# A change to a kernel

A Trainium2 kernel in Tile. Each change is traced through the code before it is run; then its result is given, and at the end why.

## The inputs

From the reference program:

~~~python
D_MODEL = 1024
BATCH = 1
SEQ = 1024
DEPTH = 1
DEC_BATCH = 1
DEC_SEQ = 64
PAST_LEN = 128
CHUNK = 64
EPS = 1e-6
ROPE_THETA = 10000.0
N_HEADS_A = 8
N_KV_A = 2
GROUP_A = N_HEADS_A // N_KV_A
HD_A = 64
D_ATT_A = N_HEADS_A * HD_A
D_KV_A = N_KV_A * HD_A
N_IDX_HEADS = 8
D_IDX = 32
D_QIDX = N_IDX_HEADS * D_IDX
IDX_SCALE = (N_IDX_HEADS * D_IDX) ** -0.5
TOPK_MAX = 256
Q_BLOCK = 128
POOL_WINDOWS = (2, 4, 8, 16)
N_POOL_GROUPS = 4
POOL_GROUP = 128
D_POOL = N_POOL_GROUPS * POOL_GROUP
POOL_HIST = 15
N_MEM = 256
N_HEADS_M = 4
HD_M = 128
D_MEM_ATT = N_HEADS_M * HD_M
N_BRANCH = 3
D_FF = -(-(8 * D_MODEL) // (3 * 256)) * 256
IN_WIDTHS = (D_ATT_A, D_KV_A, D_KV_A, D_QIDX, D_IDX, N_IDX_HEADS, D_POOL, D_MEM_ATT, N_BRANCH * D_MODEL)
D_IN = D_ATT_A + 2 * D_KV_A + D_QIDX + D_IDX + N_IDX_HEADS + D_POOL + D_MEM_ATT + N_BRANCH * D_MODEL
kernel_name = 'hybrid_dsa_pool_memory_streaming_step'
_drawn_inputs = setup_inputs
def setup_inputs(seed: int = 0) -> dict:
    key = jax.random.key(seed)
    ks = jax.random.split(key, 32)
    f32 = jnp.float32
    L = DEPTH
    def nrm(k, shape, scale):
        return jax.random.normal(k, shape, f32) * scale
    def gain(k, shape):
        return 1.0 + 0.1 * jax.random.normal(k, shape, f32)
    return {
        'x_prompt': nrm(ks[0], (BATCH, SEQ, D_MODEL), 1.0),
        'x_sample': nrm(ks[1], (DEC_BATCH, DEC_SEQ, D_MODEL), 1.0),
        'mem_prompt': nrm(ks[2], (BATCH, N_MEM, D_MODEL), 1.0),
        'cache_a_k': nrm(ks[3], (L, DEC_BATCH, PAST_LEN, N_KV_A, HD_A), 1.0),
        'cache_a_v': nrm(ks[4], (L, DEC_BATCH, PAST_LEN, N_KV_A, HD_A), 1.0),
        'cache_idx_k': nrm(ks[5], (L, DEC_BATCH, PAST_LEN, D_IDX), 1.0),
        'cache_pool': nrm(ks[6], (L, DEC_BATCH, POOL_HIST, D_POOL), 1.0),
        'cache_mem_k': nrm(ks[7], (L, DEC_BATCH, N_MEM, N_HEADS_M, HD_M), 1.0),
        'cache_mem_v': nrm(ks[8], (L, DEC_BATCH, N_MEM, N_HEADS_M, HD_M), 1.0),
        'g_mix': gain(ks[9], (L, D_MODEL)),
        'w_in': nrm(ks[10], (L, D_MODEL, D_IN), D_MODEL ** -0.5),
        'g_qa': gain(ks[11], (L, HD_A)),
        'g_ka': gain(ks[12], (L, HD_A)),
        'g_kidx': gain(ks[13], (L, D_IDX)),
        'g_qm': gain(ks[14], (L, HD_M)),
        'g_mem': gain(ks[15], (L, D_MODEL)),
        'w_mem_kv': nrm(ks[16], (L, D_MODEL, 2 * D_MEM_ATT), D_MODEL ** -0.5),
        'g_km': gain(ks[17], (L, HD_M)),
        'w_pool': nrm(ks[18], (L, N_POOL_GROUPS, POOL_GROUP, POOL_GROUP), POOL_GROUP ** -0.5),
        's_pool': gain(ks[19], (L, D_POOL)),
        'w_oa': nrm(ks[20], (L, D_ATT_A, D_MODEL), D_ATT_A ** -0.5),
        'w_ob': nrm(ks[21], (L, D_POOL, D_MODEL), D_POOL ** -0.5),
        'w_om': nrm(ks[22], (L, D_MEM_ATT, D_MODEL), D_MEM_ATT ** -0.5),
        'w_out': nrm(ks[23], (L, D_MODEL, D_MODEL), D_MODEL ** -0.5),
        'g_ffn': gain(ks[24], (L, D_MODEL)),
        'w_gate': nrm(ks[25], (L, D_MODEL, D_FF), D_MODEL ** -0.5),
        'w_up': nrm(ks[26], (L, D_MODEL, D_FF), D_MODEL ** -0.5),
        'w_down': nrm(ks[27], (L, D_FF, D_MODEL), D_FF ** -0.5),
    }
def setup_inputs(seed=0):
    import zlib
    import numpy as np
    out = dict(_drawn_inputs(seed))
    spreads = {}
    factors = {'g_qa': 4.926, 'g_qm': 8.0}
    for name, (base, spread) in spreads.items():
        noise = np.random.default_rng([zlib.crc32(name.encode()), seed]).standard_normal(out[name].shape)
        drawn = base * np.exp(spread * noise) if base else spread * noise
        out[name] = jnp.asarray(drawn.astype(out[name].dtype))
    for name, factor in factors.items():
        out[name] = (out[name] * factor).astype(out[name].dtype)
    return out
~~~

## The kernel

This version passes the check below. Parts that the changes do not touch are left out, as marked.

~~~python
from contextlib import ExitStack
import concourse.bass as bass
import concourse.tile as tile
from concourse import mybir
from concourse._compat import with_exitstack
from concourse.masks import make_identity
F32 = mybir.dt.float32
F32R = mybir.dt.float32r
AF = mybir.ActivationFunctionType
OP = mybir.AluOpType
AX = mybir.AxisListType
PSUM = bass.MemoryType.PSUM
DRAM = bass.MemoryType.DRAM
D = 1024
KT = D // 128
SEQ = 1024
DEC = 64
PAST = 128
T = SEQ + DEC
NB = 9
TS = [(b * 128, min(128, T - b * 128)) for b in range(NB)]
# ... lines 22 to 26 left out
HA, HDA = 8, 64
# ... lines 28 to 40 left out
def encoder_step(ctx: ExitStack, tc: tile.TileContext, a: dict, o: list):
    nc = tc.nc
    V, A, G, PE, SP = nc.vector, nc.scalar, nc.gpsimd, nc.tensor, nc.sync
# ... lines 44 to 46 left out
    dram = ctx.enter_context(tc.tile_pool(name="dram", bufs=1, space=DRAM))
# ... lines 48 to 60 left out
        SP.dma_start(dst, bass.AP(tensor=src.tensor, offset=src.offset + off, ap=[[0, 128], [1, n]]))
# ... lines 62 to 80 left out
    def split_tiles():
        return [wl.tile([128, 1024], F32R, name=nm, tag=nm, bufs=2) for nm in ("whi", "wlo")]
    def wblock(src, shape, raw=None, hl_=None):
        n = 1
        for s in shape:
            n *= s
        letters = "abc"[:len(shape)]
        pat = f"p ({' '.join(letters)}) -> p {' '.join(letters)}"
        kw = {l: s for l, s in zip(letters, shape)}
        raw = (raw_tile() if raw is None else raw)[:, :n]
        hi, lo = [t[:, :n] for t in (hl_ or split_tiles())]
        SP.dma_start(raw.rearrange(pat, **kw), src)
        round_hi(hi, raw)
        lo_of(lo, raw, hi)
        return hi.rearrange(pat, **kw), lo.rearrange(pat, **kw)
    last_mm = [None]
    def matmul3(ps, pairs):
        n = len(pairs) * 3
        i = 0
        for lh, ll, rh, rl in pairs:
            for l, r in ((lh, rh), (lh, rl), (ll, rh)):
                last_mm[0] = PE.matmul(ps, l, r, start=i == 0, stop=i == n - 1).ins
                i += 1
# ... lines 104 to 106 left out
    def transpose_split(src, n, hi, lo):
        for g in range(0, KT, 4):
# ... lines 109 to 119 left out
        rstd(r[:n], ss[:n], 1.0 / D)
        V.scalar_tensor_tensor(h[:n], xt[:n], r[:n], g[:n], op0=OP.mult, op1=OP.mult)
        return h
    def rope(pool, out, src, n, heads, hd, C, S):
        half = hd // 2
        sz = heads * hd
        t1 = pool.tile([128, 288], F32, name="rope1", tag="rope1", bufs=1)[:n, :sz].rearrange("p (h d) -> p h d", h=heads)
        t2 = pool.tile([128, 288], F32, name="rope2", tag="rope2", bufs=1)[:n, :sz].rearrange("p (h d) -> p h d", h=heads)
        V.tensor_tensor(t1, src, C[:n, None, :].to_broadcast([n, heads, hd]), op=OP.mult)
        V.tensor_tensor(t2[:, :, :half], src[:, :, half:], S[:n, None, :half].to_broadcast([n, heads, half]), op=OP.mult)
        V.tensor_tensor(t2[:, :, half:], src[:, :, :half], S[:n, None, half:].to_broadcast([n, heads, half]), op=OP.mult)
        V.tensor_tensor(out, t1, t2, op=OP.add)
    def token_major(w, b, n_out):
        t0, n = TS[b]
        ps = mm()[:n, :n_out]
        matmul3(ps, [(hh[:, k, t0:t0 + n], hl[:, k, t0:t0 + n], w[0][:, k], w[1][:, k]) for k in range(KT)])
        return ps
    def tm_weights(pool, src, n, bufs=1):
        hi = pool.tile([128, KT, n], F32R, name="tmhi", tag="tmhi", bufs=bufs)
        lo = pool.tile([128, KT, n], F32R, name="tmlo", tag="tmlo", bufs=bufs)
        step = 1024 // n
        for k0 in range(0, KT, step):
            k1 = min(KT, k0 + step)
            raw = wp.tile([128, 1024], F32, name="raw", tag="raw", bufs=3)[:, :(k1 - k0) * n]
            raw = raw.rearrange("p (k j) -> p k j", j=n)
            SP.dma_start(raw, src[:, k0:k1])
            round_hi(hi[:, k0:k1], raw)
            lo_of(lo[:, k0:k1], raw, hi[:, k0:k1])
        return hi, lo
    def chunks_of(n):
        return [(0, n)] if n <= 512 else [(0, n // 2), (n // 2, n // 2)]
    def bank_view(ps, n):
        c = chunks_of(n)
        return ps.rearrange("p (c x) -> p c x", x=512)[:, :len(c), :c[0][1]]
    def as_view(t, n):
        return t.rearrange("p (c x) -> p c x", x=chunks_of(n)[0][1])
    side_m = dram.tile([KT, 2, 128, T], F32, name="side_m")
    side_a = dram.tile([KT, 2, 128, T], F32, name="side_a")
    gate_b = dram.tile([KT, 128, T], F32, name="gate_b")
    q_t = dram.tile([NB, 128, HA, 128], F32, name="q_t")
    q_m = dram.tile([T, 512], F32, name="q_m")
    k_t = dram.tile([128, 2, 2, SEQ + PAST + DEC], F32, name="k_t")
# ... lines 162 to 167 stand in the diff
        return wp.tile([128, 1024], F32, name="raw", tag="raw", bufs=3)
    def head_norm(pool, ps, n, heads, hd, out):
        junk = pool.tile([128, 128], F32, name="hjunk", tag="hjunk", bufs=1)
        ss = pool.tile([128, heads], F32, name="hss", tag="hss", bufs=2)
        for h in range(heads):
            A.activation(junk[:n, :hd], ps[:, h * hd:(h + 1) * hd], AF.Square, accum_out=ss[:n, h:h + 1])
        r = pool.tile([128, heads], F32, name="hr", tag="hr", bufs=2)
        rstd(r[:n], ss[:n], 1.0 / hd)
        pv = ps.rearrange("p (h d) -> p h d", h=heads)
        V.tensor_tensor(out, pv, r[:n, :, None].to_broadcast([n, heads, hd]), op=OP.mult)
    def gate_block(w, xh_, xl_, ps):
        matmul3(ps, [(w[0][:, k], w[1][:, k], xh_[:, k], xl_[:, k]) for k in range(KT)])
    sel_c = tc.tile_pool(name="sel", bufs=1, side="right")
    sel = sel_c.__enter__()
    nkey = [128 * (b + 1) for b in range(8)] + [PAST + DEC]
    score = [sel.tile([128, nkey[b]], F32, name=f"score{b}") for b in range(NB)]
    hpool_c = tc.tile_pool(name="hpool", bufs=1, side="right")
    fil = hpool = hpool_c.__enter__()
    hh = hpool.tile([128, KT, T], F32R, name="hh")
    hl = hpool.tile([128, KT, T], F32R, name="hl")
    def fraw():
        return fil.tile([128, 1024], F32, name="fraw", tag="fraw", bufs=1)
    def fgate(f):
        return wblock(a["w_gates"][f], (KT, 128), fraw())
    def fps(cn):
        return psum[0].tile([128, 512], F32, name="fl", tag="fl", bufs=n_fl[0])[:, :cn]
    def fsig(w, c0, cn):
        ps = fps(cn)
        gate_block(w, hh[:, :, c0:c0 + cn], hl[:, :, c0:c0 + cn], ps)
        sg = fil.tile([128, 384], F32, name="fsg", tag="fsg", bufs=FSG)[:, :cn]
        A.activation(sg, ps, AF.Tanh, scale=0.5)
        return sg
    first = []
    ip_c = tc.tile_pool(name="idx", bufs=1)
    ip = ip_c.__enter__()
    with tc.tile_pool(name="xphase", bufs=1) as xp:
        gmix = xp.tile([128, D], F32, name="gmix")
        for b in range(NB):
            t0, n = TS[b]
            xt = xp.tile([128, D], F32, name="xt", tag="xt", bufs=2) if b % 2 else raw_tile()
            SP.dma_start(xt[:n], xrows(b))
            if b == 0:
# ... lines 210 to 216 left out
            transpose_split(xt, n, hh[:, :, t0:t0 + n], hl[:, :, t0:t0 + n])
# ... lines 218 to 223 left out
    if True:
# ... lines 225 to 231 left out
        kstack = ip.tile([128, SEQ + PAST + DEC], F32R, name="kstack")
# ... lines 233 to 242 left out
        stack_key(ck, 128, SEQ)
# ... lines 244 to 260 left out
        def idx_trans(b, qr, wv):
            t0, n = TS[b]
            stack_key(qr[:n, 8], n, t0 if b < 8 else SEQ + PAST)
# ... lines 264 to 277 left out
        def idx_scores(b, qt, wv):
            n = TS[b][1]
            nk = nkey[b]
            k0 = 0 if b < 8 else SEQ
# ... lines 282 to 301 left out
    with tc.tile_pool(name="mem", bufs=1) as mp:
# ... lines 303 to 306 left out
        mh = mp.tile([128, KT, 256], F32R, name="mh")
        ml = mp.tile([128, KT, 256], F32R, name="ml")
        for i in range(2):
            xt = raw_tile()
# ... lines 311 to 313 left out
        for c in range(4):
            w = tm_weights(mp, a["w_mem_kv"][c], 256)
            for i in range(2):
                ts = slice(i * 128, (i + 1) * 128)
                ps = mm()[:, :256]
                matmul3(ps, [(mh[:, k, ts], ml[:, k, ts], w[0][:, k], w[1][:, k]) for k in range(KT)])
# ... lines 320 to 322 left out
                if c < 2:
                    head_norm(mp, ps, 128, 2, 128, kv)
                    V.tensor_tensor(kv, kv, gkm[:, None, :].to_broadcast([128, 2, 128]), op=OP.mult)
                    SP.dma_start(o[6][ts, cs], kf)
                    SP.dma_start(mem_k[ts, cs], kf)
                else:
                    A.copy(kf, ps)
                    SP.dma_start(o[7][ts, cs], kf)
                    SP.dma_start(mem_v[ts, cs], kf)
    bp_c = tc.tile_pool(name="bmix", bufs=1)
    bp = bp_c.__enter__()
    bh = bp.tile([128, 4, T], F32R, name="bh")
    bl = bp.tile([128, 4, T], F32R, name="bl")
    if True:
        W0 = 15 + SEQ + 15
# ... lines 338 to 342 left out
        with tc.tile_pool(name="pool", bufs=1) as pp:
            fix = pp.tile([128, 4, 16], F32, name="fix")
            SP.dma_start(fix, bass.AP(tensor=a["fix"].tensor, offset=a["fix"].offset, ap=[[0, 128], [16, 4], [1, 16]]))
            hist = raw_tile()
# ... lines 347 to 352 left out
            pwr = raw_tile()[:, :512]
# ... lines 354 to 356 left out
            def pooled(g, ph, pl):
                for c0, cn in CH:
                    c1 = c0 + cn
                    ps = mm()[:, :cn]
                    matmul3(ps, [(pwh[:, g], pwl[:, g], ph[:, c0:c1], pl[:, c0:c1])])
                    A.activation(bh[:, g, c0:c1], ps, AF.Copy, scale=spool_c[:, g:g + 1])
                    V.scalar_tensor_tensor(bl[:, g, c0:c1], ps, spool_c[:, g:g + 1], bh[:, g, c0:c1].bitcast(F32),
                                           op0=OP.mult, op1=OP.subtract)
            wait = []
            for g, win in enumerate(WINDOWS):
                wts = [pp.tile([128, 1024], F32R, name=nm, tag=nm, bufs=1) for nm in ("uhi", "ulo")]
                wh, wlo = wblock(a["w_ub"][g], (KT, 128), None, wts)
                e = pp.tile([128, E_], F32, name="e", tag="e", bufs=1)
                V.memset(e[:, 0:15], 0.0)
                G.tensor_scalar(e[:, 15 + SEQ:W0], hc[:, g], 1.0, 1.0, op0=OP.mult, op1=OP.mult)
                for c0, cn in CH:
                    ps = mm()
                    gate_block((wh, wlo), hh[:, :, c0:c0 + cn], hl[:, :, c0:c0 + cn], ps[:, :cn])
                    m = min(cn, SEQ - c0)
# ... lines 376 to 381 left out
                PE.transpose(ps[:15, 0:128], e[:, SEQ:SEQ + 15], ident)
# ... lines 383 to 395 left out
                ph = phl.tile([128, T], F32R, name="ph", tag="ph", bufs=1)
                pl = phl.tile([128, T], F32R, name="pl", tag="pl", bufs=1)
                for d0, d1, s0 in ((0, SEQ, 15), (SEQ, T, W0)):
# ... lines 399 to 402 left out
    with tc.tile_pool(name="qm", bufs=1) as tp:
# ... lines 404 to 414 left out
    with tc.tile_pool(name="qa", bufs=1) as qp:
# ... lines 416 to 469 left out
        vc = raw_tile()[:, :128]
        SP.dma_start(vc, a["cache_a_v"])
        keep_v(vc.rearrange("p (k d) -> p k d", k=2), 128, SEQ)
        kc = raw_tile()[:, :128]
        SP.dma_start(kc, a["cache_a_k"])
        last = (key_split(kc.rearrange("p (k d) -> p k d", k=2), 128), 128, keys_to(SEQ, 128))
        tables("g_ka")
        w = tm_weights(qp, a["w_kv"], 256)
        for b in range(NB):
            t0, n = TS[b]
            ps = token_major(w, b, 256)
            kn = qp.tile([128, 4, HDA], F32, name="qn", tag="qn", bufs=2)[:, :2]
            head_norm(qp, ps[:, :128], n, 2, HDA, kn[:n])
            kr = qp.tile([128, 4, HDA], F32, name="qr", tag="qr", bufs=2)
            rope(qp, kr[:n, :2], kn[:n], n, 2, HDA, cosa[:, b], sina[:, b])
            A.copy(kr[:n, 2:].rearrange("p h d -> p (h d)"), ps[:, 128:])
            kf = kr[:n, :2].rearrange("p h d -> p (h d)")
            vf = kr[:n, 2:].rearrange("p h d -> p (h d)")
            SP.dma_start(o[2][t0:t0 + n] if b < 8 else o[8], kf)
            SP.dma_start(o[3][t0:t0 + n] if b < 8 else o[9], vf)
            kd = key_split(kr[:n, :2], n)
            four_t(*last)
            c0 = t0 if b < 8 else SEQ + PAST
            keep_v(kr[:n, 2:], n, c0)
            last = (kd, n, keys_to(c0, n))
        four_t(*last)
    def fill_gate(base, dst, f0=0, f1=KT):
        for f in range(f0, f1):
            w = fgate(base + f)
            for c0, cn in CH:
                A.dma_start(dst[f, :, c0:c0 + cn], fsig(w, c0, cn))
    def fill_ob():
        for f in range(KT):
            if f % 2 == 0:
                ow = wblock(a["w_ob"][f:f + 2].rearrange("f p k j -> p f k j"), (2, 4, 128), fraw())
            for c0, cn in CH:
                c1 = c0 + cn
                pt = fil.tile([128, 384], F32, name="fpt", tag="fpt", bufs=3)[:, :cn]
                SP.dma_start(pt, gate_b[f, :, c0:c1])
                ps = fps(cn)
                matmul3(ps, [(ow[0][:, f % 2, k], ow[1][:, f % 2, k], bh[:, k, c0:c1], bl[:, k, c0:c1]) for k in range(4)])
                V.scalar_tensor_tensor(pt, pt, 1.0, ps, op0=OP.add, op1=OP.mult)
                SP.dma_start(side_m[f, 1, :, c0:c1], pt)
    om_w = {}
    def merge_bufs(src, f, c0, c1):
        t = gp.tile([128, 2, 384], F32, name="gt", tag="gt", bufs=4)[:, :, :c1 - c0]
# ... lines 516 to 529 stand in the diff
    for c0, cn in CH:
        for f, w in enumerate(first):
            A.dma_start(gate_b[f, :, c0:c0 + cn], fsig(w, c0, cn))
    fill_gate(8, gate_b, 2, 8)
    fill_gate(16, side_m[:, 0], 0, 8)
    fill_ob()
    MS = 128 ** -0.5
    if True:
        moh, mol = bh, bl
        gp_c = tc.tile_pool(name="gp", bufs=1)
        gp = gp_c.__enter__()
        with tc.tile_pool(name="matw", bufs=1) as mp:
            def mem_softmax(ps, n):
                pv = ps[:n].rearrange("p (h m) -> p h m", h=2)
                mx = mp.tile([128, 2], F32, name="mx", tag="mx", bufs=3)[:n]
                V.tensor_reduce(mx, pv, axis=AX.X, op=OP.max)
                V.tensor_scalar(mx, mx, -MS, None, op0=OP.mult)
                ex = mp.tile([128, 2, 256], F32, name="ex", tag="ex", bufs=2)[:n]
                sm = mp.tile([128, 2], F32, name="sm", tag="sm", bufs=3)[:n]
                for h in range(2):
                    A.activation(ex[:, h], pv[:, h], AF.Exp, bias=mx[:, h:h + 1], scale=MS, accum_out=sm[:, h:h + 1])
                V.reciprocal(sm, sm)
                for h in range(2):
                    G.tensor_scalar(ex[:, h], ex[:, h], sm[:, h:h + 1], 0.5, op0=OP.mult, op1=OP.mult)
                return ex
            def probs_t(ex, n):
                pt = mm()
                for j in range(4):
                    PE.transpose(pt[:, j * 128:j * 128 + n], ex[:, j // 2, (j % 2) * 128:(j % 2) * 128 + 128], ident[:n, :n])
                return pt.rearrange("p (j t) -> p j t", j=4)[:, :, :n]
            def mem_tiles(ksrc, vsrc, half):
                cs = slice(half * 256, half * 256 + 256)
                kc = raw_tile()[:, :512].rearrange("p (i c) -> p i c", i=2)
                SP.dma_start(kc, ksrc[:, cs].rearrange("(i p) c -> p i c", p=128))
                vc = raw_tile()[:, :512].rearrange("p (i c) -> p i c", i=2)
                SP.dma_start(vc, vsrc[:, cs].rearrange("(i p) c -> p i c", p=128))
                pt = mm()
                for h in range(2):
                    for i in range(2):
                        PE.transpose(pt[:, h * 256 + i * 128:h * 256 + i * 128 + 128], kc[:, i, h * 128:(h + 1) * 128], ident)
                return pt, vc
            def queries(t0, n, half):
                qn = mp.tile([128, 256], F32, name="qn", tag="qn", bufs=2)[:n]
                SP.dma_start(qn, q_m[t0:t0 + n, half * 256:half * 256 + 256])
                ps = mm()
# ... lines 575 to 580 stand in the diff
            def gates_between(lag=2):
                while gates and (not lag or (KT * 3 - len(gates)) * 11 // 12 <= len(steps) - 1):
                    f, (c0, cn) = gates.pop(0)
                    if c0 == 0:
                        gate_w[:] = fgate(f)
                    with tc.issue_after(steps[max(0, len(steps) - 1 - lag)]):
                        A.dma_start(side_a[f, 0, :, c0:c0 + cn], fsig(gate_w, c0, cn))
            for half in range(2):
                hs2 = slice(2 * half, 2 * half + 2)
                pt, vc = mem_tiles(mem_k, mem_v, half)
                kh = mp.tile([128, 512], F32R, name="kh", tag="kh", bufs=1)
                kl = mp.tile([128, 512], F32R, name="kl", tag="kl", bufs=1)
                A.copy(kh, pt)
                lo_of(kl, pt, kh)
                vh = mp.tile([128, 2, 256], F32R, name="vh", tag="vh", bufs=1)
                vl = mp.tile([128, 2, 256], F32R, name="vl", tag="vl", bufs=1)
                A.copy(vh, vc)
                lo_of(vl, vc, vh)
                def query_of(t):
                    ps = queries(t * 128, 128, half)
                    qh = mp.tile([128, 256], F32R, name="qh", tag="qh", bufs=2)
                    ql = mp.tile([128, 256], F32R, name="ql", tag="ql", bufs=2)
                    A.activation(qh, ps, AF.Copy, scale=gqm_c)
                    V.scalar_tensor_tensor(ql, ps, gqm_c, qh.bitcast(F32), op0=OP.mult, op1=OP.subtract)
                    return qh, ql
                def probs_of(qh, ql):
                    lg = mm()
                    for h in range(2):
                        hs = slice(h * 128, (h + 1) * 128)
                        ms = slice(h * 256, (h + 1) * 256)
                        matmul3(lg[:, ms], [(qh[:, hs], ql[:, hs], kh[:, ms], kl[:, ms])])
                    return mem_softmax(lg, 128)
                def values_of(t, ex, pp_):
                    i = t % 2
                    if i == 0:
                        pp_[:] = [mp.tile([128, 4, 256], F32R, name="ph", tag="ph", bufs=1),
                                  mp.tile([128, 4, 256], F32R, name="pl", tag="pl", bufs=1)]
                    ph, pl = pp_
                    js = slice(i * 128, (i + 1) * 128)
                    pt = probs_t(ex, 128)
                    A.copy(ph[:, :, js], pt)
                    lo_of(pl[:, :, js], pt, ph[:, :, js])
                    if i == 0:
                        return
                    ps = mm()
                    for h in range(2):
                        hs = slice(h * 128, (h + 1) * 128)
                        matmul3(ps[:, h * 256:(h + 1) * 256],
                                [(vh[:, i, hs], vl[:, i, hs], ph[:, h * 2 + i], pl[:, h * 2 + i]) for i in range(2)])
                    pv = ps.rearrange("p (h t) -> p h t", h=2)
# ... lines 631 to 636 stand in the diff
                        kct = raw_tile()[:, :512]
                        A.copy(kct, pt)
                        sm_[:] = [vc, kct]
                    if t == 2:
                        ps = queries(SEQ, 64, half)
                        qs = mp.tile([128, 128], F32, name="qss", tag="qss", bufs=1)
                        A.activation(qs, ps, AF.Copy, scale=gqm_c)
                        sm_.append(qs)
                    if t == 4:
                        lg = mm()
                        for h in range(2):
                            PE.matmul(lg[:64, h * 256:(h + 1) * 256], sm_[2][:, h * 64:(h + 1) * 64],
                                      sm_[1][:, h * 256:(h + 1) * 256], start=True, stop=True)
                        sm_.append(mem_softmax(lg, 64))
                    if t == 6:
                        pt = probs_t(sm_[3], 64)
                        pT = mp.tile([128, 256], F32, name="pTs", tag="qn", bufs=2).rearrange("p (j t) -> p j t", j=4)
                        A.copy(pT, pt)
                        sm_.append(pT)
                    if t == 7:
                        ps = mm()[:, :128]
                        for h in range(2):
                            for i in range(2):
                                PE.matmul(ps[:, h * 64:(h + 1) * 64], sm_[0][:, i, h * 128:(h + 1) * 128],
                                          sm_[4][:, h * 2 + i], start=i == 0, stop=i == 1)
# ... lines 662 to 667 stand in the diff
                        qs_[t] = query_of(t)
                    if 0 <= t - 1 < 8:
                        exs[t - 1] = probs_of(*qs_[t - 1])
                    if 0 <= t - 3 < 8:
                        values_of(t - 3, exs[t - 3], pp_)
# ... lines 673 to 679 stand in the diff
    kv_c = tc.tile_pool(name="kvp", bufs=1)
    kT = kv_c.__enter__().tile([128, 2, 2, SEQ + PAST + DEC], F32R, name="kT")
    def load_keys(c0, c1):
        SP.dma_start(kT[:, :, :, c0:c1].bitcast(F32), k_t[:, :, :, c0:c1])
    load_keys(0, 384)
    for b in range(2):
        V.memset(score[b], 0.0)
        V.memset(score[b][0:64, nkey[b] - 64:], -NEG)
    def select(tag, tiles, on_act):
        ns = len(tiles)
        def small(name, dt=F32):
            return hpool.tile([128, ns], dt, name=f"{name}_{tag}")
        junk = hpool.tile([128, max(nkey[b] for b in tiles)], F16, name=f"junk_{tag}")
        ssum, cut0, cuta, cutb, sgn = small("ssum"), small("cut0"), small("cuta"), small("cutb"), small("sgn")
        tbit, cand, hit = small("tbit", I32), small("cand", I32), small("hit", I32)
        V.memset(ssum, 0.0)
        V.memset(tbit, -2 ** 31 if on_act else 0)
        cols = [(j, b, TS[b][1], nkey[b], 256 if b < 8 else 48) for j, b in enumerate(tiles)]
        for j, b, n, nk, k in cols:
            js = slice(j, j + 1)
            if on_act:
                va, vb_ = float(2 * k - nk - 1), 0.0
            else:
                va, vb_ = k - (nk + 1) / 2.0, (nk + 1) / 2.0
            V.memset(cuta[:, js], va)
            V.memset(cutb[:, js], vb_)
            V.memset(cut0[:, js], va + vb_)
            if b < 8:
                V.memset(score[b][0:64, nk - 64:], INADM)
        def count(bias, scale=None):
            for j, b, n, nk, k in cols:
                sc = score[b][:n]
                bj = 0.0 if bias is None else bias[:n, j:j + 1]
                sj = ssum[:n, j:j + 1]
                if on_act:
                    A.activation(junk[:n, :nk], sc, AF.Sign, bias=bj,
                                 scale=1.0 if scale is None else scale[:n, j:j + 1], accum_out=sj)
                else:
                    V.tensor_scalar(junk[:n, :nk], sc, bj, None, op0=OP.is_ge, op1=OP.add, accum_out=sj)
        def signed(b, n, j):
            V.tensor_scalar(score[b][:n], score[b][:n], sgn[:n, j:j + 1], None, op0=OP.mult)
        count(None)
# ... lines 722 to 743 left out
            for j, b, n, nk, k in cols:
                V.tensor_scalar(snk[:, j:j + 1], cuta[:, j:j + 1], 0.5, (1 + nk) / 2.0, op0=OP.mult, op1=OP.add)
                signed(b, n, j)
                V.tensor_scalar(junk[:n, :nk], score[b][:n], cand[:n, j:j + 1].bitcast(F32), None,
                                op0=OP.is_ge, op1=OP.add, accum_out=ssum[:n, j:j + 1])
            V.tensor_tensor(hit, ssum, snk, op=OP.is_ge)
            V.copy_predicated(tbit, hit, cand)
        thr, rank, step, got = small("thr"), small("rank"), small("step"), small("got")
        V.tensor_tensor(thr, tbit.bitcast(F32), sgn, op=OP.mult)
        V.memset(rank, 0.0)
        for j, b, n, nk, k in cols:
            signed(b, n, j)
            V.memset(cut0[:, j:j + 1], float(2 * k - nk) if on_act else float(k))
            s = score[b][:n]
            above = junk[:n, :nk]
            V.tensor_scalar(above, s, thr[:n, j:j + 1], 4096.0, op0=OP.is_gt, op1=OP.mult)
            V.scalar_tensor_tensor(s, s, thr[:n, j:j + 1], ramp[:n, :nk], op0=OP.is_equal, op1=OP.mult)
            V.tensor_tensor(s, s, above, op=OP.add)
        for bit in range(10, -1, -1):
            if on_act:
                V.tensor_scalar(step, rank, -1.0, 0.5 - 2.0 ** bit, op0=OP.mult, op1=OP.add)
            else:
                V.tensor_scalar(step, rank, 2.0 ** bit, None, op0=OP.add)
            count(step)
            V.tensor_tensor(got, ssum, cut0, op=OP.is_ge)
            V.scalar_tensor_tensor(rank, got, 2.0 ** bit, rank, op0=OP.mult, op1=OP.add)
        for j, b, n, nk, k in cols:
            V.tensor_scalar(score[b][:n], score[b][:n], rank[:n, j:j + 1], -NEG, op0=OP.is_lt, op1=OP.mult)
    ramp = hpool.tile([128, 1024], F16, name="ramp")
    G.iota(ramp, pattern=[[-1, 1024]], base=1024, channel_multiplier=0, allow_small_or_imprecise_dtypes=True)
    select("a", ACT_SEL, True)
    select("v", DVE_SEL, False)
    hpool_c.__exit__(None, None, None)
    ps1_c.__exit__(None, None, None)
    ps2_c = tc.tile_pool(name="ps2", bufs=1, space=PSUM)
    psum[0] = ps2_c.__enter__()
    n_mm[0], n_fl[0] = 2, 1
    kv2_c = tc.tile_pool(name="kvp2", bufs=1, side="right")
    kvp = kv2_c.__enter__()
    vb = kvp.tile([128, 10, 2, 2, HDA], F32R, name="vb")
    aoh, aol = bh, bl
    ORDER = (0, 2, 1, 3)
    BLOCKS = (2, 0, 1, 3, 8, 4, 5, 6, 7)
# ... lines 787 to 799 stand in the diff
                    load_values(0, 4)
                if b == 3:
                    load_values(4, 9)
                    SP.dma_start(vb[:64, 9].rearrange("p k s d -> p (k s d)").bitcast(F32),
# ... lines 804 to 809 stand in the diff
            if True:
                probs = []
                sm = ap_.tile([128, 4], F32, name="sm", tag="sm", bufs=4)[:n]
                for g in ORDER:
                    h = kv * 4 + g
                    if nk > 512:
                        lg = tr()
                    elif g in (0, 1):
                        lp = tr()
                        lg = lp[:, :512]
                    else:
                        lg = lp[:, 512:]
                    for i, (c, cn) in enumerate(chunks_of(nk)):
                        for s in range(2):
                            PE.matmul(lg[:n, i * 512:i * 512 + cn], qT[:, h, :n], kT[:, kv, s, k0 + c:k0 + c + cn],
                                      start=s == 0, stop=s == 1)
                    pr = wide("pr")[:n, :nk]
                    mx = ap_.tile([128, 1], F32, name="mx", tag="mx", bufs=4)[:n]
                    V.tensor_tensor_reduce(as_view(pr, nk), bank_view(lg, nk)[:n], as_view(score[b][:n], nk),
                                           scale=1.0, scalar=3.4e38, op0=OP.add, op1=OP.min, accum_out=mx)
                    A.activation(pr, pr, AF.Exp, bias=mx, scale=-1.0, accum_out=sm[:, len(probs):len(probs) + 1])
                    probs.append(pr)
                G.tensor_tensor(sm, sm, mone[:n].to_broadcast([n, 4]), op=OP.pow)
                for j, pr in enumerate(probs):
                    G.tensor_scalar(pr, pr, sm[:, j:j + 1], 0.5, op0=OP.mult, op1=OP.mult)
                return probs
        def values(b, kv, probs):
            t0, n = TS[b]
            nk = nkey[b]
            blocks = [(j * 128, 128, j) for j in range(nk // 128)] if b < 8 else [(0, 128, 8), (128, 64, 9)]
            if True:
                acc = psum[0].tile([128, 512], F32, name="acc", tag="acc", bufs=1)[:, :4 * n]
                nj = len(blocks)
                for ji, (c, cn, vi) in enumerate(blocks):
                    pt = mm() if rest or ji % 3 != 2 else fps(512)
                    for i in range(4):
                        PE.transpose(pt[:cn, i * n:(i + 1) * n], probs[i][:, c:c + cn], ident[:n, :n])
                    ph = ap_.tile([128, 512], F32R, name="ph", tag="ph", bufs=3)[:cn, :4 * n]
                    pl = ap_.tile([128, 512], F32R, name="pl", tag="pl", bufs=3)[:cn, :4 * n]
                    A.copy(ph, pt[:cn, :4 * n])
                    lo_of(pl, pt[:cn, :4 * n], ph)
                    vv = vb[:cn, vi, kv].rearrange("p s d -> p (s d)")
                    for i, r in enumerate((ph, pl)):
                        PE.matmul(acc, vv, r, start=ji == 0 and i == 0, stop=ji == nj - 1 and i == 1)
                ot = ap_.tile([128, 2, 256], F32, name="ot", tag="ot", bufs=1)[:, :, :2 * n]
                A.copy(ot[0:64, 0], acc[64:128, :2 * n])
                A.copy(ot[64:128, 0], acc[0:64, 2 * n:])
                V.tensor_tensor(ot[0:64, 1], acc[0:64, :2 * n], ot[0:64, 0], op=OP.add)
                V.tensor_tensor(ot[64:128, 1], acc[64:128, 2 * n:], ot[64:128, 0], op=OP.add)
                av = ot[:, 1].rearrange("p (c t) -> p c t", c=2)
                cs = slice(kv * 2, kv * 2 + 2)
                A.copy(aoh[:, cs, t0:t0 + n], av)
                lo_of(aol[:, cs, t0:t0 + n], av, aoh[:, cs, t0:t0 + n])
        todo = None
        for i in range(3):
            fill_om(*rest.pop(0), other=i % 3 > 0)
        def fill(upto, n=0):
            while rest and (n > 0 or rest[0][1] <= upto):
                fill_om(*rest.pop(0))
                n -= 1
        for b in BLOCKS:
            qT = queries_t(b)
# ... lines 872 to 878 stand in the diff
        values(*todo)
    kv2_c.__exit__(None, None, None)
    kv_c.__exit__(None, None, None)
    sel_c.__exit__(None, None, None)
    ps2_c.__exit__(None, None, None)
    third[0] = 1
    yp_c = tc.tile_pool(name="yp", bufs=1, side="right")
    yp = yp_c.__enter__()
    ys = [None, yp.tile([128, KT, SETS[1][1]], F32, name="y1")]
    y_d = dram.tile([KT, 128, T], F32, name="y_d")
    mix_c, mixed = [], []
    for i in (1, 0):
        if i == 0:
            y0_c = tc.tile_pool(name="y0p", bufs=1, side="right")
            y0p = y0_c.__enter__()
            ys[0] = y0p.tile([128, KT, SETS[0][1]], F32, name="y0")
        mix_c.append(tc.tile_pool(name=f"mix{i}", bufs=1, side="right"))
        mix = mix_c[-1].__enter__()
        mixed.insert(0, [mix.tile([128, KT, SETS[i][1]], F32R, name=f"x{nm}{i}") for nm in "hl"])
    ps3_c = tc.tile_pool(name="ps3", bufs=1, space=PSUM)
    psum[0] = ctx.enter_context(ps3_c)
    n_mm[0] = 8
    for k in range(KT):
        for i, (t0, n) in enumerate(SETS):
            SP.dma_start(ys[i][:, k], a["x_t"][k][:, t0:t0 + n])
    gp_c.__exit__(None, None, None)
    row_c = tc.tile_pool(name="row", bufs=1)
    row = row_c.__enter__()
    for f in range(KT):
        sides = row.tile([128, 2, T], F32, name="side", tag="side", bufs=3)
        SP.dma_start(sides, side_a[f].rearrange("s p t -> p s t"))
        if f % 2 == 0:
            ow = wblock(a["w_oa"][f:f + 2].rearrange("f p k j -> p f k j"), (2, 4, 128))
        for c0, cn in ACH:
            c1 = c0 + cn
            gt, pin = sides[:, 0, c0:c1], sides[:, 1, c0:c1]
            ps = mm()[:, :cn]
            matmul3(ps, [(ow[0][:, f % 2, k], ow[1][:, f % 2, k], aoh[:, k, c0:c1], aol[:, k, c0:c1]) for k in range(4)])
            V.scalar_tensor_tensor(gt, gt, 1.0, ps, op0=OP.add, op1=OP.mult)
            V.tensor_tensor(pin, pin, gt, op=OP.add)
            i = int(c0 >= SETS[1][0])
            d = slice(c0 - SETS[i][0], c1 - SETS[i][0])
            A.copy(mixed[i][0][:, f, d], pin)
# ... lines 922 to 929 left out
    def out_proj(i, between={}):
# ... lines 931 to 933 left out
        for f in range(KT):
            if f in between:
                between[f]()
            wo = wblock(a["w_out"][f], (KT, 128))
            for c0, cn in ([(t0, n)] if n <= 512 else halves(i)):
                c1, d0, d1 = c0 + cn, c0 - t0, c0 - t0 + cn
# ... lines 940 to 942 left out
                SP.dma_start(y_d[f, :, c0:c1], y[:, f, d0:d1])
# ... lines 944 to 950 left out
    def norm_stat(i, sq):
# ... lines 952 to 954 left out
        for j, s in enumerate(starts):
# ... lines 956 to 960 left out
        for j, dg in enumerate(dgs):
            V.tensor_scalar(dg, ident, r[:, j:j + 1], None, op0=OP.mult)
        return dgs, starts
    def norm_rows(i, dgs, starts):
        n = SETS[i][1]
        rb = yp.tile([128, 576], F32, name="rb", tag="rb", bufs=1)
        for c0 in range(0, n, 512):
# ... lines 968 to 973 left out
            c1 = min(c0 + 512, n)
            A.copy(rb[:, c0:c1], ps[:, :c1 - c0])
        return rb
    def combos(pool, i):
        h = SETS[i][1] // 2
        return [[pool.tile([128, 4, h], F32R, name=f"{nm}{q}") for q in range(7)] for nm in ("hi", "lo")]
# ... lines 980 to 998 left out
    def pair_product(name, p, sets, outs, finish, loaded=None):
        raws = []
        for e in range(2):
            raw = raw_tile() if name == "w_up" else fa.tile([128, 1024], F32, name="fr", tag="fr", bufs=2)
            ld = SP.dma_start(raw.rearrange("p (k j) -> p k j", k=KT), a[name][p + e * NP])
# ... lines 1004 to 1049 left out
    def keep_u(i, p, u, t):
        c0, c1 = UC[i], UC[i + 1]
# ... lines 1052 to 1054 left out
        def store():
            SP.dma_start(u_d[p][0, :, c0:c1], b11)
            SP.dma_start(u_d[p][1:3, :, c0:c1].rearrange("q p t -> p q t"), u[:, 1])
            SP.dma_start(u_d[p][3:7, :, c0:c1].rearrange("q p t -> p q t"), t)
        return store
    def down_load(p):
        pool, tag, n = ((dn, "ud", T), (b12_p, "b12", 1024))[p % 2 == 0]
        rs = [pool.tile([128, n], F32, name="dr", tag=tag, bufs=2)[:, :1024] for e in range(2)]
        for e, r in enumerate(rs):
            SP.dma_start(r.rearrange("p (f j) -> p f j", f=KT), a["w_down"][2 * p + e])
# ... lines 1065 to 1071 left out
    def down_store(p, rs):
        for e, r in enumerate(rs):
            SP.dma_start(s_d[p][e], r)
    def direct(p, between={}):
# ... lines 1076 to 1079 left out
        for name in ("w_gate", "w_up"):
            for e in range(2):
                if (name, e) in between:
                    between[name, e]()
                w = wblock(a[name][p + e * NP], (KT, 128))
                for c in range(2):
                    ps = mm()[:, :h]
                    matmul3(ps, [(w[0][:, k], w[1][:, k], blocks[c][k // 4][0][:, k % 4], blocks[c][k // 4][1][:, k % 4])
                                 for k in range(KT)])
# ... lines 1089 to 1094 left out
        keep_u(0, p, gv, raw_tile().rearrange("p (q t) -> p q t", q=4))()
    def hidden(p, sets):
        def out(i, nm, bufs):
            h = SETS[i][1] // 2
            return fu.tile([128, 2, 2, h], F32, name=f"{nm}{i}", tag=f"{nm}{i}", bufs=bufs)
# ... lines 1100 to 1141 left out
    UC = (0, SETS[0][1] // 2, T // 2)
    u_d = [dram.tile([7, 128, T // 2], F32, name=f"u{p}") for p in range(NP)]
    s_d = [dram.tile([2, 128, 1024], F32, name=f"s{p}") for p in range(NP)]
# ... lines 1145 to 1152 left out
    b12_hl = [b12_p.tile([128, 4, 256], F32R, name=f"b12{nm}", tag="b12", bufs=2) for nm in "hl"]
# ... lines 1154 to 1187 left out
    def down_block(q, p):
        early = late is None
        if early:
            raw, uf = raw_tile()[:, :512], fa.tile([128, 1024], F32, name="fr", tag="fr", bufs=2)[:, :T // 2]
            wh, wlo = [t[:, :512] for t in split_tiles()]
            ud = dn.tile([128, T], F32R, name="ud", tag="ud", bufs=2)
            uh, ul = ud[:, :T // 2], ud[:, T // 2:]
        else:
            raw = late.tile([128, 512], F32, name="raw2", tag="raw2", bufs=8)
            uf = late.tile([128, T // 2], F32, name="uf", tag="uf", bufs=8)
            wh, wlo = [late.tile([128, 512], F32R, name=nm, tag=nm, bufs=8) for nm in ("wh2", "wl2")]
            uh, ul = [late.tile([128, T // 2], F32R, name=nm, tag=nm, bufs=8) for nm in ("uh2", "ul2")]
# ... lines 1200 to 1211 left out
    def down_mm(acc, ops, f, i, start, stop):
        wh, wlo, uh, ul = ops
        fs, cs = slice(f * 128, f * 128 + 128), slice(UC[i], UC[i + 1])
        for j, (l, r) in enumerate(((wh, uh), (wh, ul), (wlo, uh))):
# ... lines 1216 to 1219 left out
    for q, first_, last_, fh, c, done in ((4, True, False, 1, 1, False), (2, False, True, 0, 1, False), (1, True, True, 0, 0, False),
# ... lines 1221 to 1232 left out
        for p in range(NP):
# ... lines 1234 to 1239 left out
            if q == 4 and p == 2:
                yl = late.tile([128, KT, T], F32, name="yl")
# ... lines 1242 to 1255 left out
        for f, i in FI:
            for j, ops in enumerate(held):
# ... lines 1258 to 1261 left out
_OUTS = [(1, 1024, 1024), (1, 64, 1024), (1, 1, 1024, 2, 64), (1, 1, 1024, 2, 64), (1, 1, 1024, 32), (1, 1, 15, 512),
         (1, 1, 256, 4, 128), (1, 1, 256, 4, 128), (1, 1, 64, 2, 64), (1, 1, 64, 2, 64), (1, 1, 64, 32), (1, 1, 15, 512)]
_FLAT = [(KT, 128, T), None, (1024, 128), (1024, 128), (1024, 32), (15, 512),
         (256, 512), (256, 512), (64, 128), (64, 128), (64, 32), (15, 512)]
def _rope_tables(np, half):
    inv = np.float32(10000.0) ** (-np.arange(half, dtype=np.float32) / np.float32(half))
    pos = np.concatenate([np.arange(SEQ), PAST + np.arange(DEC), np.zeros(NB * 128 - T, np.int64)]).astype(np.float32)
# ... lines 1269 to 1271 left out
def kernel(**inputs):
# ... lines 1273 to 1281 left out
    for g, win in enumerate(WINDOWS):
# ... lines 1283 to 1286 left out
    arr = {
# ... lines 1288 to 1291 left out
        "x_t": np.concatenate([x["x_prompt"][0], x["x_sample"][0]]).T.reshape(KT, 128, T),
# ... lines 1293 to 1296 left out
        "w_oa": cols(x["w_oa"][0], 128), "w_ob": cols(x["w_ob"][0], 128), "w_om": cols(x["w_om"][0], 128),
        "w_out": cols(x["w_out"][0], 128), "w_gate": cols(x["w_gate"][0], 128), "w_up": cols(x["w_up"][0], 128),
        "w_down": x["w_down"][0].reshape(2, NP, 128, KT, 128).transpose(1, 0, 2, 3, 4).reshape(NF, 128, KT, 128),
# ... lines 1300 to 1309 left out
    outs = [nc.dram_tensor(f"out_{i}_dram", s, F32, kind="ExternalOutput").ap() if s else None for i, s in enumerate(_FLAT)]
# ... lines 1311 to 1313 left out
    y_all = np.asarray(r.results[0]["out_0_dram"]).reshape(D, T).T
    rest = tuple(np.asarray(r.results[0][f"out_{i}_dram"]).reshape(s) for i, s in enumerate(_OUTS) if i > 1)
    return (y_all[:SEQ].reshape(_OUTS[0]), y_all[SEQ:].reshape(_OUTS[1])) + rest
~~~

## The check

Each version is built for the chip and then run in the instruction-level simulator with its race detector on. The run must end, and the outputs must be finite and agree with the reference within bounds. A version can fail by a data race, a semaphore race, a deadlock, NaN or inf, wrong values, a read of memory that it has not written, or a refusal by the build. The simulator fills memory that was never written with NaN and refuses most reads of bytes that still belong to an earlier tile. Tile gives a tile its slot at its first write; tiles of one tag take their slots in the order in which the code first writes them, while other ready work may be reordered; a deadlock over slots is found when the kernel is built.

## Change 1, to the kernel above

~~~diff
--- before.py
+++ after.py
@@ -162,6 +162,7 @@
     v_t = dram.tile([SEQ + PAST + DEC, 2, 2, HDA], F32, name="v_t")
     mem_k = dram.tile([256, 512], F32, name="mem_k")
     mem_v = dram.tile([256, 512], F32, name="mem_v")
+    mo_d = dram.tile([2, 128, 4, T - 384], F32, name="mo_d")
     def xrows(b):
         return a["x_prompt"][b * 128:(b + 1) * 128] if b < 8 else a["x_sample"]
     def raw_tile():
@@ -516,14 +517,15 @@
         SP.dma_start(t, src[f, :, :, c0:c1].rearrange("s p t -> p s t"))
         return t[:, 0], t[:, 1]
     def fill_om(f, ci, other=False):
-        if f % 2 == 0:
-            om_w[ci] = wblock(a["w_om"][f:f + 2].rearrange("f p k j -> p f k j"), (2, 4, 128))
-        ow = om_w[ci]
+        if f % 2 == 0 and ci < 2:
+            om_w[0] = wblock(a["w_om"][f:f + 2].rearrange("f p k j -> p f k j"), (2, 4, 128))
+        ow = om_w[0]
         c0, cn = OCH[ci]
         c1 = c0 + cn
+        oh, ol = [t[:, :, c0 - 384:c1 - 384] for t in mo2] if ci else (bh[:, :, c0:c1], bl[:, :, c0:c1])
         gt, pin = merge_bufs(side_m, f, c0, c1)
         ps = mm()[:, :cn] if other else fps(cn)
-        matmul3(ps, [(ow[0][:, f % 2, k], ow[1][:, f % 2, k], bh[:, k, c0:c1], bl[:, k, c0:c1]) for k in range(4)])
+        matmul3(ps, [(ow[0][:, f % 2, k], ow[1][:, f % 2, k], oh[:, k], ol[:, k]) for k in range(4)])
         V.scalar_tensor_tensor(gt, gt, 1.0, ps, op0=OP.add, op1=OP.mult)
         G.tensor_tensor(pin, pin, gt, op=OP.add)
         SP.dma_start(side_a[f, 1, :, c0:c1], pin)
@@ -575,6 +577,9 @@
                 for h in range(2):
                     PE.transpose(ps[:, h * n:(h + 1) * n], qn[:, h * 128:(h + 1) * 128], ident[:n, :n])
                 return ps[:, :2 * n]
+            def keep_mo(hs2, c0, c1):
+                for i, t in enumerate((moh, mol)):
+                    SP.dma_start(mo_d[i, :, hs2, c0 - 384:c1 - 384], t[:, hs2, c0:c1].bitcast(F32))
             steps = []
             gates = [(f, c) for f in range(KT) for c in CH]
             gate_w = []
@@ -631,6 +636,8 @@
                     ts = slice((t - 1) * 128, (t + 1) * 128)
                     A.copy(moh[:, hs2, ts], pv)
                     lo_of(mol[:, hs2, ts], pv, moh[:, hs2, ts])
+                    if t > 2:
+                        keep_mo(hs2, max(384, ts.start), ts.stop)
                 def sample(t):
                     if t == 1:
                         pt, vc = mem_tiles(a["cache_mem_k"], a["cache_mem_v"], half)
@@ -662,6 +669,7 @@
                         pv = ps.rearrange("p (h t) -> p h t", h=2)
                         A.copy(moh[:, hs2, SEQ:], pv)
                         lo_of(mol[:, hs2, SEQ:], pv, moh[:, hs2, SEQ:])
+                        keep_mo(hs2, SEQ, T)
                 qs_, exs, pp_, sm_ = {}, {}, [], []
                 for t in range(11):
                     if t < 8:
@@ -673,7 +681,8 @@
                     sample(t)
                     steps.append(last_mm[0])
                     gates_between()
-    rest = [(f, ci) for ci in range(3) for f in range(KT)]
+    rest = [(f, 0) for f in range(KT)] + [(f, ci) for f in range(KT) for ci in (1, 2)]
+    mo2 = []
     gates_between(0)
     for _ in range(1):
         fill_om(*rest.pop(0))
@@ -787,13 +796,16 @@
     KEYS_AT = {0: (384, 768), 3: (768, SEQ + PAST + DEC)}
     with tc.tile_pool(name="att", bufs=1, side="right") as ap_:
         def wide(name):
-            return ap_.tile([128, 1024], F32, name=name, tag="pr", bufs=12)
+            wides[0] += 1
+            return raw_tile() if wides[0] % 5 == 0 else ap_.tile([128, 1024], F32, name=name, tag="pr", bufs=8)
+        wides = [0]
+        mo2[:] = [ap_.tile([128, 4, T - 384], F32R, name=f"mo2{nm}") for nm in "hl"]
         def load_values(b0, b1):
             SP.dma_start(vb[:, b0:b1].rearrange("p b k s d -> p b (k s d)").bitcast(F32),
                          v_t[b0 * 128:b1 * 128].rearrange("(b p) k s d -> p b (k s d)", p=128))
         def queries_t(b):
             n = TS[b][1]
-            qT = ap_.tile([128, HA, 128], F32R, name="qT", tag="qT", bufs=3)
+            qT = ap_.tile([128, HA, 128], F32R, name="qT", tag="qT", bufs=2)
             ld = SP.dma_start(qT[:, :, :n].bitcast(F32), q_t[b, :, :, :n])
             with tc.issue_after(ld.ins):
                 if b == BLOCKS[0]:
@@ -804,6 +816,9 @@
                                  v_t[SEQ + PAST:].rearrange("p k s d -> p (k s d)"))
                 if b in KEYS_AT:
                     load_keys(*KEYS_AT[b])
+                if b == BLOCKS[0]:
+                    for i in range(2):
+                        SP.dma_start(mo2[i].bitcast(F32), mo_d[i])
             return qT
         def softmax(b, kv, qT):
             n, nk, k0 = TS[b][1], nkey[b], 0 if b < 8 else SEQ
@@ -872,7 +887,7 @@
             for kv in range(2):
                 probs = softmax(b, kv, qT)
                 if todo:
-                    fill(todo[0] // 3 if todo[0] < 8 else 2)
+                    fill(0)
                     values(*todo)
                 todo = (b, kv, probs)
                 fill(-1, 1)
~~~

### Trace

**Step 1. The hunks.**
- H1: new DRAM tile `mo_d`, [2, 128, 4, 704] (T − 384 = 704).
- H2: `fill_om` keeps one weight pair `om_w[0]`, loaded when f is even and ci < 2. For ci > 0 the moving operands come from `mo2`.
- H3: `keep_mo` copies columns of `moh`/`mol` to `mo_d`.
- H4, H5: `keep_mo` is called in `values_of` for t > 2, and in `sample` for SEQ..T.
- H6: `rest` is reordered: eight (f, 0), then (f, 1), (f, 2) interleaved.
- H7: every fifth `wide` tile comes from tag `raw` (bufs=3); `pr` goes from 12 to 8; two `mo2` tiles [128, 4, 704] F32R; `qT` goes from 3 to 2.
- H8: `mo2` is loaded from `mo_d` at `BLOCKS[0]`.
- H9: `fill(0)` replaces the block-dependent bound.

**Step 2. Is all of `mo_d` written?** `values_of` returns early for even t, so the tail runs for t = 1, 3, 5, 7 with `ts` = 0:256, 256:512, 512:768, 768:1024.
- t=3 stores 384:512 to `mo_d` 0:128.
- t=5 stores to 128:384, and t=7 to 384:640.
- `keep_mo(hs2, SEQ, T)` stores 640:704.

Both halves run, so heads 0:2 and 2:4 are covered, for hi and lo. Each store follows the `A.copy` and `lo_of` of its columns. The `bitcast(F32)` makes both sides F32, so these SP DMAs do no cast. The load `mo2[i].bitcast(F32)` ← `mo_d[i]` is [128, 4, 704] on both sides. All 704 columns have a writer.

**Step 3. Indices into `mo2`.** `OCH` is left out. The old bound `todo[0] // 3` tied chunk 0 to blocks 0–2, that is 384 tokens, and chunk 1 to blocks 3–5. That matches the offset 384, so `c0 - 384` starts at 0 for ci = 1.

**Step 4. Pop order.** One pop precedes attention: (0,0). `for i in range(3)` pops (1,0), (2,0), (3,0). Number the softmax calls S1..S18, two per block of `BLOCKS`.
- After S1 (b=2, kv0), `fill(-1, 1)` pops (4,0).
- After S2, `fill(0)` pops (5,0), (6,0), (7,0), and only then `values(2,0)` overwrites `aoh` = `bh` at 256:384. Every chunk-0 read of `bh` is traced ahead of that write.
- `fill(-1, 1)` after S2 pops (0,1). It reads `mo2`, loaded in `queries_t(2)` before S1.
- After S3 comes (0,2), after S4 (1,1), and so on; after Sn comes entry n−2 of sixteen. (7,2) is popped after S17.

`rest` is empty by the end. From S2 on, no `fill_om` reads `bh`.

**Step 5. Weights.** (f,1) with f even loads f:f+2. (f,2), (f+1,1) and (f+1,2) reuse it through `f % 2`. For chunk 0, every even f loads. Loads with ci = 1 fall after S2, S6, S10 and S14. `whi`/`wlo` have two slots, and no other `wblock` is printed in this phase; the pair stays valid over its four uses because a tile's release depends on all its accessors.

**Step 6. Which `wide` calls take `raw`?** The only printed call is `wide("pr")`, four per softmax, so Sn holds calls 4n−3..4n. Multiples of 5 fall as follows:
- 5 in S2, 10 in S3, 15 in S4, 20 in S5.
- S1 and S6 have none; 25 in S7, 30 in S8, 35 in S9, 40 in S10.
- S11 has none; 45 in S12 through 60 in S15; S16 has none; 65 in S17, 70 in S18.

A probability tile of Sn is released by the transposes of `values(Sn)`, traced after S(n+1). In trace order at most two softmax sets are live.

**Step 7. Can `pr` with 8 slots jam?** Two adjacent sets need at most 4 + 3 = 7 `pr` tiles, since no two raw-free calls are adjacent (S1, S6, S11, S16). Even 8 would fit. S(n+1) needs only slots of S(n−1), whose `values` is traced before it. No `pr` allocation waits on later code.

**Step 8. Can `raw` with 3 slots jam?** First writes in order, W being a `wblock` load: W(4,0), P5, W(6,0), W(0,1), P10, P15, P20, W(2,1), P25, and on.
- At W(6,0), P5 is live and W(4,0) frees after `round_hi` and `lo_of`.
- At W(0,1), P5 is live until `values(S2)`, which is traced later. The other two slots held W(4,0) and W(6,0), both freed by their own splits.
- At P10, P5 is live and W(0,1) is freed by its split.
- At P15, `values(S2)` has been traced and P10 is live. P20 is the same case with P15.
- At W(6,1), after S14: P50 (S13) is consumed by `values(S13)`, traced just before; P55 is live.

At most two raw probability tiles are held by later code, which leaves a third slot. The pool description says slots come from a free pool, and same-tag first writes keep code order. In strict rotation, W(0,1) would follow W(4,0), P10 would follow P5, and that needs a closer look in step 9.

**Step 9. P10 against P5.** P10 is the third raw allocation after P5 (W(6,0), W(0,1), P10). Under rotation it would wait for `values(S2)`. `values(S2)` needs S2's normalised tiles, `vb`, `acc`, `mm` slots and `ph`/`pl`; it reads nothing from S3. The scheduler orders by readiness, so it can run ahead. With free-pool allocation P10 simply takes the slot of W(6,0). The same pattern recurs nowhere with a data edge from S(n+1) into `values(Sn)`. No cycle forms in either reading.

**Step 10. Stale raw holders and shape.** Earlier `raw` tiles (`vc`, `kct` in `sm_`) have their last readers in the memory phase. `raw_tile()` is [128, 1024] F32, like `pr`, and `[:n, :nk]` is written whole by `tensor_tensor_reduce` before any read. Its writers on VectorE, ScalarE and GpSimd all address SBUF.

**Step 11. `qT` with two slots.** The printed loop calls `queries_t(b)` once per block, and only that block's logit matmuls read it. The load for block i+1 waits on the matmuls of block i−1. The `mo2` loads sit under `issue_after(ld.ins)` of the first `qT` load, which has a free slot. Their data comes only from the earlier `mo_d` stores, and the added edge points backwards.

**Step 12. Space in `att`, per partition.**
- Added: 2 × 4 × 704 × 4 = 22,528 B.
- Removed: 4 × 4,096 = 16,384 B of `pr` and 8 × 128 × 4 = 4,096 B of `qT`.
- Net: +2,048 B.

The allocations of other pools live here are partly left out, so the total cannot be formed. No PSUM tag changes.

**Step 13. Weighing.** Coverage of `mo_d`, the pop order, the weight reuse and the slot counts all close on printed lines. The riskiest new access is the read of `mo2` in `fill_om(0,1)`. It is closed by `SP.dma_start(mo2[i].bitcast(F32), mo_d[i])`, traced before S1, over a fully stored `mo_d`. What remains possible is a refusal for the extra 2 KiB, then a slot cycle on `raw`; neither follows from the printed lines. The version is expected to pass.

Verdict before the run: it passes the check (chance of passing: 70 in 100).

### Result

The version passed the check.

## Why change 1 passed

A near version read memory that it had not written, or went out of bounds:

~~~text
RuntimeError: Attempt to read data for sbuf tensor mo2h_8581 (id: 1029) accessed memory that's potentially conflicting with
  - hh_105 (line 187, id: 19)
~~~

From that version to this one:

~~~diff
--- before.py
+++ after.py
@@ -817,5 +817,5 @@
                 if b in KEYS_AT:
                     load_keys(*KEYS_AT[b])
-                if b == BLOCKS[1]:
+                if b == BLOCKS[0]:
                     for i in range(2):
                         SP.dma_start(mo2[i].bitcast(F32), mo_d[i])
~~~

The riskiest new access is the read of `mo2` in `fill_om` for `ci` > 0. The rule comes from the code and the stated checker behaviour: a tile gets its slot at its first write, and most reads of bytes that still belong to an earlier tile are refused. So the load must be written in the code before the first such read.

`BLOCKS` starts (2, 0, …). During block 2, `fill(-1, 1)` after kv 0 pops (4,0). After kv 1, `fill(0)` pops (5,0), (6,0), (7,0), and `fill(-1, 1)` then pops (0,1), the first reader of `mo2`, still inside block 2. `if b == BLOCKS[0]:` puts `SP.dma_start(mo2[i].bitcast(F32), mo_d[i])` in `queries_t(2)`, ahead of that pop. `keep_mo` has stored columns 0:128, 128:384, 384:640 and 640:704 for both halves by then.

The near version has `if b == BLOCKS[1]:`, which loads in `queries_t(0)`, after the pop of (0,1). Its message names a read of `mo2h_8581` conflicting with `hh_105`, which `hpool` held on the right side before `att`. The reader is likely the first matmul of `fill_om(0,1)`; the message does not name the instruction. On a chip (not run), that matmul would likely take stale bytes into `side_a`.

The trace in hindsight. Step 4 decided it: (0,1) is popped after S2, behind the load in `queries_t(2)`. Step 4's "after Sn comes entry n−2 of sixteen" holds when entries are counted from 0: (0,1) is entry 0 after S2, and (7,2) is entry 15 after S17. One sentence of step 4 is false as worded: "From S2 on, no `fill_om` reads `bh`". The pops (5,0), (6,0) and (7,0) follow S2 and read `bh`; the claim holds from (0,1) on. Step 3 inferred the left-out `OCH`. The pass settles the 2,048 B of growth in step 12 and the `raw` slot cycle of steps 8 and 9.

To carry over. When a change adds a reloaded copy of a buffer that is read by work popped from a queue such as `rest`, run the pops by hand and confirm that the load is written in the code before the first pop that reads the copy.
